# A change to a kernel

A Trainium2 kernel in raw Bass. Each change is traced through the code before it is run; then its result is given, and at the end why.

## The inputs

From the reference program:

~~~python
D_MODEL = 1024
BATCH = 1
SEQ = 1024
DEPTH = 1
MIX_WIDTH = D_MODEL
POOL_WIDTH = MIX_WIDTH // 2
SGU_WIDTH = MIX_WIDTH - POOL_WIDTH
POOL_WINDOWS = (2, 4, 8, 16)
POOL_GROUPS = len(POOL_WINDOWS)
POOL_GROUP_DIM = POOL_WIDTH // POOL_GROUPS
SGU_CHUNK = 128
SGU_HEADS = 4
SGU_HEAD_DIM = SGU_WIDTH // SGU_HEADS
IN_PROJ_WIDTH = POOL_WIDTH + 2 * SGU_WIDTH
PEER_HEADS = 8
PEER_N_KEYS = 128
PEER_N_EXPERTS = PEER_N_KEYS * PEER_N_KEYS
PEER_D_KEY = 256
PEER_HALF = PEER_D_KEY // 2
PEER_TOPK = 16
PEER_TOKEN_BLOCK = 128
N_MOD = 6
EPS = 1e-6
kernel_name = "hybrid_pool_sgu_peer_adaln"
_drawn_inputs = setup_inputs
def setup_inputs(seed: int = 0) -> dict:
    key = jax.random.key(seed)
    ks = jax.random.split(key, 20)
    f = jnp.float32
    D = D_MODEL
    L = DEPTH
    nrm = lambda k, shape, s: jax.random.normal(k, shape, f) * s
    return {
        "x": nrm(ks[0], (BATCH, SEQ, D), 1.0),
        "c": nrm(ks[1], (BATCH, D), 1.0),
        "w_ada": nrm(ks[2], (L, D, N_MOD * D), 0.5 * D ** -0.5),
        "b_ada": nrm(ks[3], (L, N_MOD * D), 0.02),
        "g_norm1": 1.0 + nrm(ks[4], (L, D), 0.05),
        "w_in": nrm(ks[5], (L, D, IN_PROJ_WIDTH), D ** -0.5),
        "w_pool": nrm(ks[6], (L, POOL_GROUPS, POOL_GROUP_DIM, POOL_GROUP_DIM), POOL_GROUP_DIM ** -0.5),
        "pool_scale": 1.0 + nrm(ks[7], (L, POOL_WIDTH), 0.1),
        "sgu_ln_g": 1.0 + nrm(ks[8], (L, SGU_WIDTH), 0.05),
        "sgu_ln_b": nrm(ks[9], (L, SGU_WIDTH), 0.02),
        "w_spatial": nrm(ks[10], (L, SGU_HEADS, SGU_CHUNK, SGU_CHUNK), SGU_CHUNK ** -0.5),
        "b_spatial": 1.0 + nrm(ks[11], (L, SGU_HEADS, SGU_CHUNK), 0.05),
        "w_out": nrm(ks[12], (L, MIX_WIDTH, D), MIX_WIDTH ** -0.5),
        "g_norm2": 1.0 + nrm(ks[13], (L, D), 0.05),
        "w_query": nrm(ks[14], (L, D, PEER_HEADS * PEER_D_KEY), D ** -0.5),
        "sub_keys": nrm(ks[15], (L, PEER_HEADS, 2, PEER_N_KEYS, PEER_HALF), PEER_HALF ** -0.5),
        "expert_down": nrm(ks[16], (L, PEER_N_EXPERTS, D), D ** -0.5),
        "expert_up": nrm(ks[17], (L, PEER_N_EXPERTS, D), PEER_HEADS ** -0.5),
        "g_final": 1.0 + nrm(ks[18], (D,), 0.05),
    }
def setup_inputs(seed=0):
    import zlib
    import numpy as np
    out = dict(_drawn_inputs(seed))
    spreads = {}
    factors = {'g_norm1': 2.98,
     'pool_scale': 2.839,
     'sgu_ln_g': 6.421,
     'sgu_ln_b': 27.971,
     'b_spatial': 4.462,
     'g_norm2': 14.271}
    for name, (base, spread) in spreads.items():
        noise = np.random.default_rng([zlib.crc32(name.encode()), seed]).standard_normal(out[name].shape)
        drawn = base * np.exp(spread * noise) if base else spread * noise
        out[name] = __import__('jax').numpy.asarray(drawn.astype(out[name].dtype))
    for name, factor in factors.items():
        out[name] = (out[name] * factor).astype(out[name].dtype)
    return out
~~~

## The kernel

This version passes the check below. Parts that the changes do not touch are left out, as marked.

~~~python
from contextlib import ExitStack
import numpy as np
import concourse.bass as bass
from concourse import mybir
F32 = mybir.dt.float32
U32 = mybir.dt.uint32
ALU = mybir.AluOpType
ACT = mybir.ActivationFunctionType
AX_X = mybir.AxisListType.X
P = 128
D = 1024
SEQ = 1024
TILES = SEQ // P
KC = D // P
HALF = 512
QUADS = 4
QROWS = P // QUADS
QCOLS = D // QUADS
POOL_WINDOWS = (2, 4, 8, 16)
GROUPS = len(POOL_WINDOWS)
HALO = max(POOL_WINDOWS)
IN_WIDTH = 3 * HALF
N_MOD = 6
SHIFT1, SCALE1, GATE1, SHIFT2, SCALE2, GATE2 = range(N_MOD)
HEADS = 8
SIDES = 2 * HEADS
KEYS = 128
TOPK = 16
SLOTS = HEADS * TOPK
EPS = 1e-6
LOWEST = -3.0e38
PAIR = 2
PAIRS = HEADS // PAIR
TURNS = TILES * PAIRS
TURN = PAIR * TOPK
GATHERS = TURN // QUADS
SIDE = KC * P + KEYS
RING_MIX = 6
RING = 8
MIX_TILES = 2
LATE_SLOT = 268
LATE_ORDER = (6, 7, 4, 5, 0, 1, 2, 3)
ADA_STAGE = (0, 1, 0, 1, 0, 0)
ADA_FILL = (1, 1, 2, 2, 3, 4)
ROOT1, FACTOR1, SCALE_H, TURN_H, COPY_H = 0, 1, 2, 3, 4
PROJECT_V, NORM_V, ROOT_V, SCALE_V = 5, 9, 10, 12
PROJECT_A, PROJECT_U, SPATIAL, COPY_A, COPY_U = 9, 13, 14, 13, 21
WINDOWS, MEANS, GATED, POOLED, COPY_Y, PROJECT_OUT, RESIDUAL = 21, 22, 23, 24, 25, 25, 34
MIX_STEPS = RESIDUAL + 1
MIX_HEAD = PROJECT_A
# ... lines 51 to 66 stand in the diff
C_IOTA = C_QUADS + P
C_OWN = C_IOTA + TOPK
C_EPS = C_OWN + QUADS
C_ALL = C_EPS + 1
def shape_constants():
# ... lines 72 to 76 left out
    out[:, C_OWN:C_OWN + QUADS] = s // QROWS == np.arange(QUADS)
# ... lines 78 to 83 left out
class Slot:
    def __init__(self, g, batch, group, column, segment):
        self.g, self.batch, self.group, self.column, self.segment = g, batch, group, column, segment
        self.tile, self.s = g // SLOTS, g % SLOTS
        self.ring = g % RING_MIX if g < LATE_SLOT else LATE_ORDER[g % RING]
        self.fill, self.before = 0, None
        self.first = self.last = self.opens = False
def slot_table():
    table, starts = [], []
    for t in range(TILES):
        for n, turns in enumerate(BATCHES[t]):
            for group in range(QUADS):
                starts.append((len(table), t, group))
                for q in turns:
                    for i in range(GATHERS):
                        x = Slot(len(table), turns, group, (group * PAIRS + q) * GATHERS + i, len(starts) - 1)
                        x.first = n == 0 and group % 2 == 0 and q == turns[0] and i == 0
                        x.last = n == len(BATCHES[t]) - 1 and q == turns[-1] and i == GATHERS - 1
                        x.opens = group == 0 and q == turns[0] and i == 0
                        table.append(x)
    fills, last = [0] * RING, [None] * RING
    for x in table:
        fills[x.ring] += 1
        x.fill, x.before = fills[x.ring], last[x.ring]
        last[x.ring] = x.g
# ... lines 109 to 117 stand in the diff
        if streamed(_e) and (_e or _b < 2):
            LOAD_OF[_e, _b] = len(LOAD_OF)
def wide_bank_uses():
    uses = [(-5, ("turn", 0, 0)), (-4, ("turn", 0, 1)), (-3, ("copy", 0, 0)), (-2, ("copy", 0, 1)), (-1, ("moved", 0))]
    for k in range(1, len(SEGMENTS)):
        uses += [(SEGMENTS[k - 1][0] + 1 + 2 * half, ("copy", k, half)) for half in range(2)]
# ... lines 124 to 130 stand in the diff
        while g in taken or g + 1 in taken:
            g += 1
        taken |= {g, g + 1}
        uses += [(g, ("moved", e))]
    uses.sort()
    return {what: n for n, (_, what) in enumerate(uses)}, {what: g for g, what in uses}
WIDE_USE, WIDE_AT = wide_bank_uses()
def build(nc, x, w_ada, b_ada, columns, w_in, w_pool, pool_scale, w_spatial_t, b_spatial, w_out, g_norm2,
          sides, experts, g_final, constants, first_constants, x1_dram, out):
    with ExitStack() as ctx:
        def sb(name, shape, dt=F32):
            return ctx.enter_context(nc.sbuf_tensor(name, shape, dt))
        def sem(name):
            return ctx.enter_context(nc.semaphore(name))
# ... lines 145 to 157 stand in the diff
        shift2 = sb("shift2", [P, D])
        scale2 = sb("scale2", [P, D])
        gate2 = sb("gate2", [P, QCOLS])
        gf = sb("gf", [P, QCOLS])
        h2_cur = sb("h2_cur", [P, D])
        h2_next = sb("h2_next", [P, D])
        y = h2_next[:, :].rearrange("p (g n) -> p g n", g=QUADS)
        gate1 = h2_next
        h2_t = sb("h2_t", [P, KC, P])
        h2_t_flat = h2_t[:, :, :].rearrange("p k t -> p (k t)")
        pool_scale_row = h2_t_flat[:, 0:HALF]
        x_buf = sb("x_buf", [P, D])
        h_buf = sb("h_buf", [P, D])
        mixed_t = h_buf[:, :].rearrange("p (k t) -> p k t", k=KC)
        h_t_flat = sb("h_t", [P, D])
        h_t = h_t_flat[:, :].rearrange("p (k t) -> p k t", k=KC)
        x1_fin = h_t_flat[:, :].rearrange("p (g n) -> p g n", g=QUADS)
        end = HALO + P
        sums_2_8 = h_t_flat[:, 0:GROUPS * end].rearrange("p (g t) -> p g t", t=end)
        sums_4_16 = h_t_flat[:, GROUPS * end:(2 * GROUPS - 1) * end].rearrange("p (g t) -> p g t", t=end)
# ... lines 178 to 180 left out
        a_t = sb("a_t", [P, GROUPS, end])
        diag = sb("diag", [P, RING, QROWS])
# ... lines 183 to 186 left out
        cand = wide[:, HALF:2 * HALF].rearrange("p (h k) -> p h k", h=PAIR)
        cand2 = wide[:, 2 * HALF:3 * HALF].rearrange("p (h k) -> p h k", h=PAIR)
        score2 = wide[:, 2 * HALF:3 * HALF].rearrange("p (b k) -> p b k", b=4)
        first_factors = wide[:, 2 * HALF:3 * HALF].rearrange("p (g t) -> p g t", g=GROUPS)
        totals = {SHIFT1: wide[:, 0:D], SCALE1: vn_u[:, :], GATE1: gate1[:, :], SHIFT2: shift2[:, :],
# ... lines 192 to 195 left out
        sel_f = sb("sel_f", [P, 2, PAIR, TOPK])
        found = sb("found", [P, 2, PAIR, TOPK])
        best = sb("best", [P, PAIR, TOPK])
# ... lines 199 to 214 left out
        quads = const[:, C_QUADS:C_QUADS + P]
# ... lines 216 to 218 left out
        eps = const[:, C_EPS:C_EPS + 1]
# ... lines 220 to 222 left out
        cols = sb("cols", [P, 5 * KC])
        b_shift1, b_scale1, g1_cols = (cols[:, i * KC:(i + 1) * KC] for i in range(3))
        ln_g, ln_b = cols[:, 3 * KC:3 * KC + GROUPS], cols[:, 3 * KC + GROUPS:4 * KC]
        c_cols = cols[:, 4 * KC:5 * KC]
        shift1 = sb("shift1", [P, KC])
        scale1 = sb("scale1", [P, KC])
        c_act = sb("c_act", [P, KC])
        stat = sb("stat", [P, 24])
# ... lines 231 to 234 left out
        sums = sb("sums", [P, 2, PAIR])
        ps_sum = ctx.enter_context(nc.psum_tensor("ps_sum", [P, QUADS, QCOLS], F32))
        ps_mod = ps_sum[:, :, :].rearrange("p g n -> p (g n)")
        ps_small = ctx.enter_context(nc.psum_tensor("ps_small", [P, HALF], F32))
        ps_s = ps_small[:, P:2 * P]
        ps_mod1 = ps_small[:, 0:2 * KC]
        ps_wide = ctx.enter_context(nc.psum_tensor("ps_wide", [P, HALF], F32))
        ps_m01 = ctx.enter_context(nc.psum_tensor("ps_m01", [P, D], F32))
        ps_m2 = ctx.enter_context(nc.psum_tensor("ps_m2", [P, HALF], F32))
        ps_m3 = ctx.enter_context(nc.psum_tensor("ps_m3", [P, HALF], F32))
        ps_v, ps_a, ps_u, ps_sgu, ps_y = ps_m2, ps_m3, ps_m01[:, 0:HALF], ps_m01[:, HALF:D], ps_m2
        ps_out = [ps_m01[:, 0:HALF], ps_m3[:, :]]
        ps_moved, ps_pair = ps_wide[:, 0:2 * TURN], ps_wide[:, 0:QUADS]
# ... lines 248 to 259 left out
        s_x1n = sem("x1_next_loaded")
        s_x1f = sem("x1_final_loaded")
        s_x1_st = sem("x1_stored")
        s_out = sem("out_stored")
# ... lines 264 to 270 stand in the diff
        s_mod1_ps = sem("mod1_columns_summed")
        s_mod_ps = sem("mod_halves_summed")
        s_mod = sem("mod_halves_ready")
        s_mod1 = sem("mod1_column_steps")
# ... lines 275 to 303 left out
        s_o = sem("out_psum_ready")
# ... lines 305 to 310 left out
        s_wide_ps = sem("wide_bank_filled")
        s_wide_sb = sem("wide_bank_copied")
        s_q = sem("side_query_psum_ready")
        s_q_sb = sem("side_query_ready")
        s_score = sem("side_score_psum_ready")
# ... lines 316 to 320 left out
        s_row = [sem(f"expert_row{r}_landed") for r in range(RING)]
        s_free = sem("ring_slots_used")
        s_dots = sem("dots_ready")
        s_gelu = sem("gelu_ready")
        s_weight = sem("weights_ready")
        s_diag = sem("diags_ready")
        s_scaled = sem("sums_scaled")
        s_added = sem("residual_added")
# ... lines 329 to 334 stand in the diff
        block = ctx.enter_context(nc.Block())
        def quarter(c):
            return slice(c * QROWS, (c + 1) * QROWS)
        def mixer_steps(g):
            return [(t, g - at) for t, at in MIX_AT.items() if 0 <= g - at < MIX_STEPS]
        def side_weights(e, b):
# ... lines 341 to 347 stand in the diff
        @block.sync
        def _(sp):
            sp.dma_start(cols[:, :], columns).then_inc(s_cols, 16)
            def load_ada(m, half):
                if m == GATE1:
                    sp.wait_ge(s_acc, 4 * half + 4)
                elif m > GATE1:
                    sp.wait_ge(s_acc, (m - 2 if m < GATE2 else SCALE2) * KC + 4 * half + 4)
                part = ada_stage[ADA_STAGE[m]][:, 4 * half:4 * half + 4, :]
                sp.dma_start(part, w_ada[m, half]).then_inc(s_ada_w[2 * ADA_STAGE[m] + half], 16)
# ... lines 358 to 364 left out
            def load_side(e, b):
                n = LOAD_OF[e, b]
                if n >= 2:
                    before = [key for key, m in LOAD_OF.items() if m == n - 2][0]
                    sp.wait_ge(s_score, 4 * before[0] + before[1] + 1)
                sp.dma_start(side_buf[n % 2], sides[4 * (e % PAIRS) + b]).then_inc(s_side[n % 2], 16)
            def load_x1_next(t):
                sp.wait_ge(s_x1_st, 16 * (t + 1))
                if t >= 2:
                    sp.wait_ge(s_out, 64 * (t - 1))
# ... lines 375 to 378 left out
            def load_x1_final(t):
                if t == 0:
                    sp.wait_ge(s_pooled, 5)
                elif t == 1:
                    sp.wait_ge(s_pooled, TILES)
                else:
# ... lines 385 to 394 stand in the diff
            load_ada(SHIFT1, 1)
            load_ada(SCALE1, 0)
            load_ada(SCALE1, 1)
            sp.dma_start(w_sp_t[:, :], w_spatial_t).then_inc(s_small, 16)
# ... lines 399 to 408 left out
            for m in (GATE1, SHIFT2, SCALE2):
                sp.dma_start(totals[m][0:1, :], b_ada[m * D:(m + 1) * D].unsqueeze(0)).then_inc(s_b_ada, 16)
# ... lines 411 to 419 left out
            for c in range(QUADS):
                at = GATE2 * D + c * QCOLS
                sp.dma_start(gate2[quarter(c), :], b_ada[at:at + QCOLS].partition_broadcast(QROWS)).then_inc(s_gate2_b, 16)
                sp.dma_start(gf[quarter(c), :],
                             g_final[c * QCOLS:(c + 1) * QCOLS].partition_broadcast(QROWS)).then_inc(s_gf, 16)
            sp.wait_ge(s_acc, (SHIFT2 + 1) * KC)
            for b in range(2):
                load_side(0, b)
            for b in range(2, 4):
                sp.dma_start(ring[FIRST_SIDES[b]][:, 0:SIDE], sides[b]).then_inc(s_side0, 16)
# ... lines 430 to 438 left out
            for g in range(TILES * SLOTS):
                t, s = g // SLOTS, g % SLOTS
                for tile, at in MIX_AT.items():
                    if g == at + RESIDUAL:
                        store_x1(tile)
                        if tile + 1 < TILES:
                            load_x(tile + 1)
                    if tile == 4 and g == at + MEANS + 1:
                        load_x1_final(0)
                    if tile == TILES - 1 and g == at + POOLED + 1:
                        load_x1_final(1)
                if g - 4 in SIDE_AT and SIDE_AT[g - 4] in LOAD_OF:
                    n = LOAD_OF[SIDE_AT[g - 4]] + 2
                    if n in follows:
                        load_side(*follows[n])
                if t and s == ADD_SLOT + 1 and t >= MIX_TILES:
                    load_x1_final(t)
                if t and s == NORM_SLOT + END_LATER[t] + 1:
# ... lines 457 to 468 stand in the diff
            for row in (gate1, shift2, scale2):
                nc.gpsimd.memset(row[:, :], 0.0).then_inc(s_zero, 1)
            pool.wait_ge(s_acc, N_MOD * KC)
            for x in TABLE:
                if x.opens:
                    pool.wait_ge(s_placed, x.tile * PAIRS + x.batch[-1] + 1)
                if x.g == LATE_SLOT:
# ... lines 476 to 481 stand in the diff
                    ring[x.ring], None, experts,
                    bass.IndirectOffsetOnAxis(ap=rows_flat[:, x.column:x.column + 1], axis=0),
                ).then_inc(s_row[x.ring], 16)
        @block.tensor
        def _(pe):
            def columns_of(m):
                pe.wait_ge(s_acc, KC * (m + 1))
                for k in range(KC):
                    last = nc.tensor.matmul(ps_mod1[:, m * KC + k:m * KC + k + 1],
                                            totals[m][:, k * P:(k + 1) * P], ones[:, 0:1], start=True, stop=True)
                last.then_inc(s_mod1_ps, 1)
            def mod_rows(m):
                pe.wait_ge(s_acc, KC * (m + 1))
                for n in range(2):
                    part = slice(n * HALF, (n + 1) * HALF)
                    if m > GATE1:
                        pe.wait_ge(s_mod, 2 * (min(m, SCALE2 + 1) - GATE1) - 1 + n)
                    nc.tensor.matmul(ps_mod[:, part], ones, totals[m][:, part], start=True, stop=True).then_inc(s_mod_ps, 1)
            def mixer(n, t):
                if n == TURN_H:
# ... lines 502 to 504 left out
                    for k in range(KC):
# ... lines 506 to 508 left out
                if PROJECT_V <= n < PROJECT_V + 4:
# ... lines 510 to 517 left out
                    if k0 == 0 and t == 5:
                        pe.wait_ge(s_ssq3, QUADS)
                    for k in (k0, k0 + 1):
                        last = nc.tensor.matmul(ps_v[:, :], h_t[:, k, :], w_in_sb[:, 0, k, :],
                                                start=(k == 0), stop=(k == KC - 1))
# ... lines 523 to 544 left out
                if n == SPATIAL:
# ... lines 546 to 548 left out
                    for g in range(GROUPS):
                        part = slice(g * P, (g + 1) * P)
                        last = nc.tensor.matmul(ps_sgu[:, part], vn[:, part], w_sp_t[:, part], start=True, stop=True)
                    last.then_inc(s_sgu, 1)
                if n == POOLED:
# ... lines 554 to 556 left out
                    for g in range(GROUPS):
                        part = slice(g * P, (g + 1) * P)
# ... lines 559 to 561 left out
                if PROJECT_OUT <= n < PROJECT_OUT + 8:
                    part, half, pair = (n - PROJECT_OUT) // 4, (n - PROJECT_OUT) // 2 % 2, (n - PROJECT_OUT) % 2
# ... lines 564 to 574 left out
                    for i in (2 * pair, 2 * pair + 1):
                        k = (1 - part) * GROUPS + i
                        last = nc.tensor.matmul(ps_out[half], mixed_t[:, k, :],
                                                w_out_sb[:, k, half * HALF:(half + 1) * HALF],
                                                start=(part == 0 and i == 0), stop=(part == 1 and i == GROUPS - 1))
                    if n == PROJECT_OUT + 7:
                        last.then_inc(s_o, 1)
            def turn_h2(t, half):
                source, use = h2_next if t else h2_cur, WIDE_USE["turn", t, half]
                pe.wait_ge(s_h2, t + 1)
                if use:
                    pe.wait_ge(s_wide_sb, use)
# ... lines 587 to 590 left out
                last.then_inc(s_wide_ps, 1)
            def spread_h2(k, half):
                start, t, group = SEGMENTS[k]
                source, use = h2_next if t and start % SLOTS == 0 else h2_cur, WIDE_USE["copy", k, half]
                pe.wait_ge(s_h2, t + 1)
                if t and start % SLOTS:
                    pe.wait_ge(s_h2c, t)
                pe.wait_ge(s_wide_sb, use)
                nc.tensor.matmul(ps_wide[:, :], quads[quarter(group), :],
                                 source[quarter(group), half * HALF:(half + 1) * HALF],
                                 start=True, stop=True).then_inc(s_wide_ps, 1)
            def query(e, b, half):
                n = 4 * e + b
                w_q, _ = side_weights(e, b)
                if half == 0:
                    pe.wait_ge(s_wide_sb, WIDE_USE["turn", e // PAIRS, 1] + 1)
                    if n in FIRST_SIDES:
                        pe.wait_ge(s_side0, 32)
# ... lines 609 to 615 stand in the diff
                        pe.wait_ge(s_q_sb, n - 1)
                    elif n == 1:
                        pe.wait_ge(s_x1, 1)
                    else:
                        pe.wait_ge(s_ymix, 1)
                for k in range(4 * half, 4 * half + 4):
                    last = nc.tensor.matmul(ps_query(n), w_q[:, k, :], h2_t[:, k, :],
                                            start=(k == 0), stop=(k == KC - 1))
                if half:
                    last.then_inc(s_q, 1)
            def scores(e, b):
                n = 4 * e + b
                _, keys = side_weights(e, b)
# ... lines 629 to 633 left out
                nc.tensor.matmul(ps_s, q_t[:, n % 2, :], keys, start=True, stop=True).then_inc(s_score, 1)
            def move_choices(e):
                pe.wait_ge(s_route, ROUTE_STEPS * (e + 1))
                pe.wait_ge(s_wide_sb, WIDE_USE["moved", e])
                own = chosen_own[:, :, :].rearrange("p g (e i j) -> p j (g e) i", e=2, j=QUADS)
                for j in range(QUADS):
                    last = nc.tensor.matmul(ps_moved[quarter(j), :], quad_rows, own[:, j, :, :], start=True, stop=True)
                last.then_inc(s_wide_ps, 1)
            def add_expert(x):
                if x.s == 0 and x.tile:
                    pe.wait_ge(s_scaled, x.tile)
                if x.g == 0:
                    pe.wait_ge(s_gate2, 1)
                pe.wait_ge(s_diag, x.g + 1)
                for c in range(QUADS):
                    last = nc.tensor.matmul(ps_sum[quarter(c), x.group, :], diag[:, x.ring, :],
# ... lines 650 to 659 stand in the diff
            pe.wait_ge(s_ones, 1)
            pe.wait_ge(s_const, 16)
            mixer(TURN_H, 0)
            columns_of(SHIFT1)
# ... lines 664 to 699 left out
            for x in TABLE:
# ... lines 701 to 703 left out
                for what, at in WIDE_AT.items():
                    if x.g == at and what[0] == "copy":
                        spread_h2(*what[1:])
                for what, at in WIDE_AT.items():
                    if x.g == at and what[0] == "turn":
                        turn_h2(*what[1:])
                if x.g in SIDE_AT:
                    query(*SIDE_AT[x.g], 0)
                if x.g - 1 in SIDE_AT:
                    query(*SIDE_AT[x.g - 1], 1)
                if x.g - 3 in SIDE_AT:
                    scores(*SIDE_AT[x.g - 3])
                for what, at in WIDE_AT.items():
                    if x.g == at and what[0] == "moved":
# ... lines 718 to 724 stand in the diff
            nc.scalar.activation(c_act[:, :], c_cols, ACT.Silu).then_inc(s_cact, 1)
            act.wait_ge(s_const, 16)
            def mixer(n, t):
                if n == ROOT1:
# ... lines 729 to 733 left out
                    nc.scalar.activation(h_buf[:, :], x_buf[:, :], ACT.Square, accum_out=stat[:, 0:1]).then_inc(s_ssq1, 1)
                    act.wait_ge(s_ssq1, 2 * t + 1)
                    nc.scalar.activation(stat[:, 1:2], stat[:, 0:1], ACT.Sqrt, bias=eps,
                                         scale=1.0 / D).then_inc(s_ssq1, 1)
                if n == SCALE_H:
                    act.wait_ge(s_rms1, t + 1)
                    nc.scalar.mul(h_buf[:, :], x_buf[:, :], stat[:, 2:3]).then_inc(s_h, 1)
                if n in (COPY_H, COPY_H + 1):
# ... lines 742 to 745 left out
                    if t == 5:
                        act.wait_ge(s_added, 1)
                    half = n - COPY_H
                    act.wait_ge(s_tr, 2 * t + half + 1)
                    for k in range(4 * half, 4 * half + 4):
                        last = nc.scalar.activation(h_t[:, k, :], ps_m01[:, k * P:(k + 1) * P], ACT.Identity,
                                                    bias=shift1[:, k:k + 1], scale=scale1[:, k:k + 1])
                    last.then_inc(s_ht, 1)
                if n == ROOT_V:
                    act.wait_ge(s_ln, 3 * t + 2)
                    nc.scalar.activation(stat[:, 6:7], v_mean_var[:, 1:2], ACT.Sqrt, bias=eps).then_inc(s_v_root, 1)
                if n == COPY_A:
# ... lines 758 to 760 left out
                    nc.scalar.copy(a_t[:, :, HALO:end],
# ... lines 762 to 775 left out
            def root2(t):
                act.wait_ge(s_stats2, 3 * (t + 1))
                nc.scalar.activation(stat[:, 4:5], stat[:, 3:4], ACT.Sqrt, bias=eps).then_inc(s_root2, 1)
            def copy_h2_t(t, half):
                if t:
                    act.wait_ge(s_q, 4 * PAIRS * t)
                act.wait_ge(s_wide_ps, WIDE_USE["turn", t, half] + 1)
                nc.scalar.copy(h2_t_flat[:, half * HALF:(half + 1) * HALF], ps_wide[:, :]).then_inc(s_wide_sb, 1)
            def copy_spread(k, half):
                if k >= 2:
                    act.wait_ge(s_dots, SEGMENTS[k - 1][0])
                act.wait_ge(s_wide_ps, WIDE_USE["copy", k, half] + 1)
                nc.scalar.copy(h2_spread[k % 2][:, half * HALF:(half + 1) * HALF], ps_wide[:, :]).then_inc(s_wide_sb, 1)
            def copy_query(e, b):
                n = 4 * e + b
                act.wait_ge(s_q, n + 1)
                if n >= 2:
                    act.wait_ge(s_score, n - 1)
                nc.scalar.copy(q_t[:, n % 2, :], ps_query(n)).then_inc(s_q_sb, 1)
            def copy_score(e, b):
                act.wait_ge(s_score, 4 * e + b + 1)
# ... lines 797 to 802 left out
            def expert_weight(x):
# ... lines 804 to 806 left out
                if x.opens:
                    act.wait_ge(s_wide_sb, WIDE_USE["moved", x.tile * PAIRS + x.batch[-1]] + 1)
                act.wait_ge(s_dots, x.g + 1)
                nc.scalar.activation(act_out[:, s:s + 1], act_in[:, s:s + 1], ACT.Gelu).then_inc(s_gelu, 1)
                act.wait_ge(s_gelu, x.g + 1)
                nc.scalar.mul(weight[:, s:s + 1], gate_flat[:, x.column:x.column + 1],
                              act_out[:, s:s + 1]).then_inc(s_weight, 1)
                act.wait_ge(s_weight, x.g + 1)
# ... lines 815 to 830 stand in the diff
            mixer(COPY_Y, 0)
            copy_mod(SHIFT2)
            root2(0)
            copy_mod(SCALE2)
# ... lines 835 to 853 left out
            for x in TABLE:
# ... lines 855 to 857 left out
                for what, at in WIDE_AT.items():
                    if x.g - 1 == at and what[0] == "copy":
                        copy_spread(*what[1:])
                for what, at in WIDE_AT.items():
                    if x.g - 1 == at and what[0] == "turn":
                        copy_h2_t(*what[1:])
                if x.tile + 1 < TILES and x.s == PREP_AT[x.tile] + ROOT2:
                    root2(x.tile + 1)
                if x.g - 2 in SIDE_AT:
                    copy_query(*SIDE_AT[x.g - 2])
                if x.g - 4 in SIDE_AT:
                    copy_score(*SIDE_AT[x.g - 4])
                if x.g - EXP_SLOT in ROUTE_AT:
                    exp_logits(ROUTE_AT.index(x.g - EXP_SLOT))
                if x.tile and x.s == SQUARE_SLOT + END_LATER[x.tile]:
# ... lines 873 to 880 stand in the diff
            dve.wait_ge(s_cact, 1)
            def sum_ada(m, halves=(0, 1)):
                stage, total, base = ada_stage[ADA_STAGE[m]], totals[m], KC * m
                rows = m in (GATE1, SHIFT2, SCALE2)
                for half in halves:
                    dve.wait_ge(s_ada_w[2 * ADA_STAGE[m] + half], 16 * ADA_FILL[m])
                    for k in range(4 * half, 4 * half + 4):
# ... lines 888 to 894 left out
                        else:
                            if k:
                                dve.wait_ge(s_acc, base + k)
                            step = nc.vector.scalar_tensor_tensor(out=total, in0=stage[:, k, :],
                                                                  scalar=c_act[:, k:k + 1], in1=total,
                                                                  op0=ALU.mult, op1=ALU.add)
                        step.then_inc(s_acc, 1)
            def mod1_columns():
                dve.wait_ge(s_mod1_ps, 2)
                nc.vector.tensor_tensor(shift1[:, :], ps_mod1[:, 0:KC], b_shift1, ALU.add).then_inc(s_mod1, 1)
                nc.vector.tensor_tensor(scale1[:, :], ps_mod1[:, KC:2 * KC], b_scale1, ALU.add).then_inc(s_mod1, 1)
                dve.wait_ge(s_mod1, 2)
                nc.vector.scalar_tensor_tensor(out=scale1[:, :], in0=scale1[:, :], scalar=1.0, in1=g1_cols,
                                               op0=ALU.add, op1=ALU.mult).then_inc(s_mod1, 1)
            def small_weights():
# ... lines 910 to 912 left out
                nc.vector.tensor_tensor(w_sp_v, w_sp_v, tril_t.unsqueeze(1).to_broadcast([P, GROUPS, P]),
# ... lines 914 to 922 left out
            def scale_w_out(n):
                dve.wait_ge(s_o, 1)
                dve.wait_ge(s_mod, 2)
                part = w_out_sb[:, 2 * n:2 * n + 2, :]
# ... lines 927 to 935 left out
            def pool_windows(t):
# ... lines 937 to 943 left out
                nc.vector.tensor_tensor(sums_2_8[:, :, 1:end], a_t[:, :, 1:end], a_t[:, :, 0:end - 1],
                                        ALU.add).then_inc(s_windows, 1)
                dve.wait_ge(s_windows, base + 1)
                nc.vector.tensor_tensor(sums_4_16[:, :, 3:end], sums_2_8[:, 1:GROUPS, 3:end],
                                        sums_2_8[:, 1:GROUPS, 1:end - 2], ALU.add).then_inc(s_windows, 1)
                dve.wait_ge(s_windows, base + 2)
                nc.vector.tensor_tensor(sums_2_8[:, 2:GROUPS, 7:end], sums_4_16[:, 1:GROUPS - 1, 7:end],
                                        sums_4_16[:, 1:GROUPS - 1, 3:end - 4], ALU.add).then_inc(s_windows, 1)
                dve.wait_ge(s_windows, base + 3)
                nc.vector.tensor_tensor(sums_4_16[:, 2:3, 15:end], sums_2_8[:, 3:4, 15:end],
                                        sums_2_8[:, 3:4, 7:end - 8], ALU.add).then_inc(s_windows, 1)
            def pool_means(t):
# ... lines 956 to 973 left out
                if t < TILES - 1:
                    nc.vector.tensor_copy(a_t[:, :, 0:HALO], a_t[:, :, P:end]).then_inc(s_halo, 1)
            def residual(t):
                dve.wait_ge(s_o, t + 1)
                if t == 0:
                    dve.wait_ge(s_mod, 2)
                    for half in range(2):
                        part = slice(half * HALF, (half + 1) * HALF)
# ... lines 982 to 984 left out
                    nc.vector.tensor_tensor(h_buf[:, :], h_buf[:, :], x_buf[:, :], ALU.add).then_inc(s_x1, 1)
                    return
                for half in range(2):
                    part = slice(half * HALF, (half + 1) * HALF)
                    last = nc.vector.tensor_tensor(h_buf[:, part], ps_out[half], x_buf[:, part], ALU.add)
                last.then_inc(s_x1, 1)
            def mixer(n, t):
                if n == FACTOR1:
                    dve.wait_ge(s_ssq1, 2 * (t + 1))
                    nc.vector.reciprocal(stat[:, 2:3], stat[:, 1:2]).then_inc(s_rms1, 1)
# ... lines 995 to 999 left out
                if n == SCALE_V:
                    dve.wait_ge(s_v_root, t + 1)
                    nc.vector.reciprocal(stat[:, 7:8], stat[:, 6:7]).then_inc(s_ln, 1)
# ... lines 1003 to 1013 left out
                if n == GATED:
# ... lines 1015 to 1025 left out
                    nc.vector.tensor_tensor(h_buf[:, HALF:D], h_buf[:, HALF:D], u_t, ALU.mult).then_inc(s_mixed, 1)
                if n == RESIDUAL:
                    residual(t)
            def stats2(t):
# ... lines 1030 to 1040 left out
                nc.vector.scalar_tensor_tensor(out=stat[:, 3:4], in0=h2_mean_var[:, 0:1], scalar=h2_mean_var[:, 0:1],
                                               in1=h2_mean_var[:, 1:2], op0=ALU.mult, op1=ALU.add).then_inc(s_stats2, 1)
            def norm2(t):
                source, target = (h2_next, h2_next) if t else (h_buf, h2_cur)
                dve.wait_ge(s_root2, t + 1)
                nc.vector.reciprocal(stat[:, 5:6], stat[:, 4:5]).then_inc(s_norm2, 1)
# ... lines 1047 to 1050 left out
                nc.vector.tensor_tensor(target[:, :], target[:, :], shift2[:, :], ALU.add).then_inc(s_h2, 1)
            def route_step(n, e):
# ... lines 1053 to 1113 left out
                elif n == 13:
                    for e2, onehot in enumerate((cand, cand2)):
                        last = nc.vector.tensor_reduce(
                            found[:, e2, :, :].rearrange("p h k -> p (h k)"),
                            onehot[:, :, :].rearrange("p h (k a) -> p (h k) a", a=TOPK), AX_X, ALU.add)
                elif n == ROWS_STEP:
                    last = nc.vector.scalar_tensor_tensor(
                        out=chosen[:, 0, :],
                        in0=found[:, 0, :, :].rearrange("p h k -> p (h k)"), scalar=float(KEYS),
                        in1=found[:, 1, :, :].rearrange("p h k -> p (h k)"), op0=ALU.mult, op1=ALU.add)
                elif n == SUM_STEP:
                    dve.wait_ge(s_exp, e + 1)
                    last = nc.vector.tensor_reduce(sums[:, 0, :], exp_v, AX_X, ALU.add)
                elif n == SUM_STEP + 1:
                    last = nc.vector.reciprocal(sums[:, 1, :], sums[:, 0, :])
                elif n == GATE_STEP:
                    last = nc.vector.tensor_tensor(
                        chosen[:, 1, :].rearrange("p (h k) -> p h k", h=PAIR), exp_v,
                        sums[:, 1, :].unsqueeze(2).to_broadcast([P, PAIR, TOPK]), ALU.mult)
                elif n == SPREAD_STEP:
                    both = chosen[:, :, :].rearrange("p e s -> p (e s)")
                    last = nc.vector.tensor_tensor(
                        chosen_own[:, :, :], both.unsqueeze(1).to_broadcast([P, QUADS, 2 * TURN]),
                        own_group.unsqueeze(2).to_broadcast([P, QUADS, 2 * TURN]), ALU.mult)
                last.then_inc(s_route, 1)
            def place_choices(e):
                dve.wait_ge(s_wide_ps, WIDE_USE["moved", e] + 1)
                moved = ps_moved.rearrange("p (g e i) -> p e g i", g=QUADS, e=2)
                columns = slice(e % PAIRS * GATHERS, (e % PAIRS + 1) * GATHERS)
                nc.vector.tensor_copy(expert_rows[:, :, columns], moved[:, 0, :, :]).then_inc(s_placed, 1)
                nc.vector.tensor_copy(gate[:, :, columns], moved[:, 1, :, :]).then_inc(s_wide_sb, 1)
            def dot(x):
                dve.wait_ge(s_row[x.ring], 16 * x.fill)
                if x.g == SEGMENTS[x.segment][0]:
                    dve.wait_ge(s_wide_sb, WIDE_USE["copy", x.segment, 1] + 1)
                down = ring[x.ring][:, 0:D]
                nc.vector.tensor_tensor_reduce(down, down, h2_spread[x.segment % 2], 1.0, 0.0, ALU.mult, ALU.add,
                                               act_in[:, x.g % TURN:x.g % TURN + 1]).then_inc(s_dots, 1)
            def take_h2(t):
                dve.wait_ge(s_h2, t + 1)
# ... lines 1154 to 1178 stand in the diff
            sum_ada(SHIFT1, (0,))
            mixer(FACTOR1, 0)
            sum_ada(SHIFT1, (1,))
            sum_ada(SCALE1)
# ... lines 1183 to 1192 left out
            mixer(RESIDUAL, 0)
# ... lines 1194 to 1197 left out
            nc.vector.scalar_tensor_tensor(out=scale2[:, :], in0=scale2[:, :], scalar=1.0, in1=h2_cur[:, :],
                                           op0=ALU.add, op1=ALU.mult).then_inc(s_gain2, 1)
# ... lines 1200 to 1208 left out
            for x in TABLE:
                dot(x)
                if x.tile and x.s == SCALE_SLOT:
                    scale_sums(x.tile - 1)
                if x.tile and x.s == ADD_SLOT + END_LATER[x.tile]:
                    add_residual2(x.tile - 1)
                if x.tile and x.s == NORM_SLOT + END_LATER[x.tile]:
                    normalize(x.tile - 1)
# ... lines 1217 to 1220 left out
                if x.tile + 1 < TILES and x.s == PREP_AT[x.tile] + STATS2:
                    stats2(x.tile + 1)
                if x.tile + 1 < TILES and x.s == PREP_AT[x.tile] + NORM2:
                    norm2(x.tile + 1)
                for e in range(1, TURNS):
                    n = x.g - ROUTE_AT[e]
                    if 0 <= n < ROUTE_STEPS:
                        route_step(n, e)
                    if x.g - 1 == WIDE_AT["moved", e]:
# ... lines 1230 to 1238 stand in the diff
    from concourse.bass_utils import run_bass_kernel_spmd
    rows = np.ascontiguousarray
    def as_columns(v):
        return np.asarray(v).reshape(-1, P).T
    b_rows = np.asarray(b_ada).reshape(N_MOD, D)
    query_sides = np.transpose(np.asarray(w_query)[0].reshape(KC, P, SIDES, P), (2, 1, 0, 3)).reshape(SIDES, P, KC * P)
    key_sides = np.transpose(np.asarray(sub_keys)[0].reshape(SIDES, KEYS, P), (0, 2, 1))
    arrays = {
        "x": rows(x),
        "w_ada": rows(np.transpose(np.asarray(w_ada)[0].reshape(P, 2, 4, N_MOD, D), (3, 1, 0, 2, 4))),
        "b_ada": rows(b_ada).reshape(-1),
        "columns": rows(np.concatenate([
            as_columns(b_rows[SHIFT1]), as_columns(b_rows[SCALE1]), as_columns(g_norm1), as_columns(sgu_ln_g),
            as_columns(sgu_ln_b), np.asarray(c).reshape(P, KC)], axis=1)),
        "w_in": rows(np.transpose(np.asarray(w_in)[0].reshape(KC, P, 3, HALF)[:, :, [2, 0, 1], :], (2, 1, 0, 3))),
# ... lines 1254 to 1256 left out
        "w_out": rows(np.transpose(np.asarray(w_out)[0].reshape(KC, P, D), (1, 0, 2))),
        "g_norm2": rows(g_norm2).reshape(-1),
        "sides": np.concatenate([query_sides, key_sides], axis=2),
# ... lines 1260 to 1265 left out
    x1_dram = nc.dram_tensor("x1_scratch", (TILES, P, D), F32).ap()
    out = nc.dram_tensor("out", (1, SEQ, D), F32, kind="ExternalOutput").ap()
# ... lines 1268 to 1270 left out
~~~

## The check

Each version is built for the chip and then run in the instruction-level simulator with its race detector on. The run must end, and the outputs must be finite and agree with the reference within bounds. A version can fail by a data race, a semaphore race, a deadlock, NaN or inf, wrong values, a read of memory that it has not written, or a refusal by the build. The simulator fills memory that was never written with NaN and refuses most reads of bytes that still belong to an earlier tile.

## Change 1, to the kernel above

~~~diff
--- before.py
+++ after.py
@@ -51,16 +51,22 @@
 MIX_AT = {1: -MIX_HEAD, 2: 31, 3: 70, 4: 109, 5: 150, 6: 190, 7: 230}
 SCALE_W_SLOTS = (3, 6, 9, 12)
 STATS2, ROOT2, NORM2, TURN_H2, COPY_H2 = 0, 1, 2, 3, 4
-PREP_AT = [45, 36] + [24] * (TILES - 2)
+PREP_AT = [45, 36, 28] + [24] * (TILES - 3)
 SCALE_SLOT, ADD_SLOT, SQUARE_SLOT, PAIR_SUM_SLOT, ROOT_SLOT, NORM_SLOT = 0, 3, 5, 7, 9, 11
 END_LATER = [0, 10] + [0] * (TILES - 2)
+SPLIT_SLOT = SLOTS * TILES - PAIR * PAIR * GATHERS
+SPLIT_SCALE, SPLIT_ADD, SPLIT_SQUARE, SPLIT_PAIR, SPLIT_ROOT, SPLIT_NORM = 1, 3, 5, 7, 9, 11
+ENDS = [(t, 0, QUADS) for t in range(TILES - 1)] + [(TILES - 1, 0, 2), (TILES - 1, 2, QUADS)]
 ROWS_STEP, SUM_STEP, GATE_STEP, SPREAD_STEP = 14, 15, 17, 18
 ROUTE_STEPS = 19
 EXP_SLOT, MOVE_SLOT = 11, 19
 SIDES_BEFORE = (20, 15, 10, 5)
+SIDES_CLOSE = (17, 13, 9, 5)
 ROUTE_AT = [None, 2, 28, 50, 74, 98]
 for _t in range(1, TILES):
     ROUTE_AT += [SLOTS * _t + s for s in (2, 28, 68, 94)][:2 if _t == TILES - 1 else 4]
+HELD_FROM = 11
+ROUTE_AT[HELD_FROM] = 289
 BATCHES = [((0,), (1,), (2,), (3,))] + [((0, 1), (2, 3))] * (TILES - 1)
 C_IDENT = 0
 C_QUADS = C_IDENT + P
@@ -109,9 +115,11 @@
     return table, starts
 TABLE, SEGMENTS = slot_table()
 FIRST_SIDES = {2: 4, 3: 5}
-SIDE_AT = {(ROUTE_AT[e] - SIDES_BEFORE[b]): (e, b) for e in range(2, TURNS) for b in range(4)}
+SIDE_AT = {(ROUTE_AT[e] - (SIDES_CLOSE if e == HELD_FROM else SIDES_BEFORE)[b]): (e, b)
+           for e in range(2, TURNS) for b in range(4)}
+assert len(SIDE_AT) == 4 * (TURNS - 2)
 def streamed(e):
-    return e // PAIRS <= MIX_TILES or e % PAIRS == 0
+    return e < HELD_FROM
 LOAD_OF = {}
 for _e in range(TURNS):
     for _b in range(4):
@@ -124,7 +132,7 @@
     for t in range(1, TILES):
         uses += [(SLOTS * (t - 1) + PREP_AT[t - 1] + TURN_H2 + 2 * half, ("turn", t, half)) for half in range(2)]
         uses += [(SLOTS * t + PAIR_SUM_SLOT + END_LATER[t], ("pair", t - 1))]
-    uses += [(SLOTS * TILES, ("pair", TILES - 1))]
+    uses += [(SPLIT_SLOT + SPLIT_PAIR, ("pair", TILES - 1)), (SLOTS * TILES, ("pair", TILES))]
     taken = {g + i for g, _ in uses for i in range(2)}
     for e in range(1, TURNS):
         g = ROUTE_AT[e] + MOVE_SLOT
@@ -145,13 +153,12 @@
         weights = sb("weights", [P, KC * (IN_WIDTH + D)])
         w_in_sb = weights[:, 0:KC * IN_WIDTH].rearrange("p (b k n) -> p b k n", b=3, k=KC)
         w_out_sb = weights[:, KC * IN_WIDTH:].rearrange("p (k n) -> p k n", k=KC)
-        held = [weights[:, n * SIDE:(n + 1) * SIDE] for n in range(4 * (PAIRS - 1))]
-        late = weights[:, KC * (IN_WIDTH + D) - (RING - RING_MIX) * 2 * D:]
+        held = [weights[:, n * SIDE:(n + 1) * SIDE] for n in range(SIDES)]
         work = sb("work", [P, RING_MIX * 2 * D + 2 * SIDE + 2 * D])
         ada_stage = [work[:, i * KC * D:(i + 1) * KC * D].rearrange("p (k n) -> p k n", k=KC) for i in range(2)]
         ring = [work[:, r * 2 * D:(r + 1) * 2 * D] for r in range(RING_MIX)]
-        ring += [late[:, (r - RING_MIX) * 2 * D:(r - RING_MIX + 1) * 2 * D] for r in range(RING_MIX, RING)]
         at_sides = RING_MIX * 2 * D
+        ring += [weights[:, SIDES * SIDE:SIDES * SIDE + 2 * D], work[:, at_sides:at_sides + 2 * D]]
         side_buf = [work[:, at_sides + i * SIDE:at_sides + (i + 1) * SIDE] for i in range(2)]
         at_spread = at_sides + 2 * SIDE
         h2_spread = [work[:, at_spread + i * D:at_spread + (i + 1) * D] for i in range(2)]
@@ -264,7 +271,7 @@
         s_side = [sem(f"side_buffer{i}_loaded") for i in range(2)]
         s_side0 = sem("first_sides_in_ring_loaded")
         s_zero = sem("rows_cleared")
-        s_held = sem("sides_held")
+        s_held = [sem("first_three_turns_sides_held"), sem("last_turns_sides_held")]
         s_cact = sem("c_act_ready")
         s_ones = sem("ones_ready")
         s_acc = sem("ada_sum_steps")
@@ -329,6 +336,7 @@
         s_ssq3 = sem("final_squares_ready")
         s_rms3 = sem("final_factor_ready")
         s_final = sem("y_ready")
+        s_spare = sem("spare_root_taken")
         x_v = x.rearrange("b (t p) d -> (b t) p d", p=P)
         out_v = out.rearrange("b (t g k) (c n) -> (b t) c k g n", g=QUADS, k=QROWS, c=QUADS)
         x1_rows = x1_dram.rearrange("t (g k) (c n) -> t c k g n", g=QUADS, c=QUADS)
@@ -341,7 +349,7 @@
             if (e, b) in LOAD_OF:
                 buf = side_buf[LOAD_OF[e, b] % 2]
             else:
-                buf = held[4 * (e % PAIRS - 1) + b] if e else ring[FIRST_SIDES[b]]
+                buf = held[4 * (e % PAIRS) + b] if e else ring[FIRST_SIDES[b]]
             return buf[:, 0:KC * P].rearrange("p (k n) -> p k n", k=KC), buf[:, KC * P:SIDE]
         def ps_query(n):
             return (ps_m2, ps_m3)[n % 2][:, 0:P] if n < 4 else ps_small[:, 0:P]
@@ -385,10 +393,11 @@
                     sp.wait_ge(s_added, t)
                 for c in range(QUADS):
                     sp.dma_start(x1_fin[quarter(c), :, :], x1_rows[t, c]).then_inc(s_x1f, 16)
-            def store_out(t):
-                sp.wait_ge(s_final, t + 1)
+            def store_out(n):
+                t, first, end = ENDS[n]
+                sp.wait_ge(s_final, n + 1)
                 for c in range(QUADS):
-                    sp.dma_start(out_v[t, c], y[quarter(c), :, :]).then_inc(s_out, 16)
+                    sp.dma_start(out_v[t, c][:, first:end, :], y[quarter(c), first:end, :]).then_inc(s_out, 16)
             sp.dma_start(const[:, :], constants).then_inc(s_const, 16)
             load_x(0)
             load_ada(SHIFT1, 0)
@@ -457,12 +466,15 @@
                     store_out(t - 1)
                 if t + 1 < TILES and s == PREP_AT[t] - 8:
                     load_x1_next(t + 1)
-                if g == LATE_SLOT + 1:
-                    sp.wait_ge(s_o, TILES)
-                    for n in range(4 * (PAIRS - 1)):
-                        sp.dma_start(held[n], sides[4 + n]).then_inc(s_held, 16)
-            store_out(TILES - 1)
-            sp.wait_ge(s_out, 64 * TILES)
+                    if tile == TILES - 1 and g == at + RESIDUAL:
+                        sp.wait_ge(s_o, TILES)
+                        for q in (PAIRS - 1, 0, 1, 2):
+                            for n in range(4 * q, 4 * q + 4):
+                                sp.dma_start(held[n], sides[n]).then_inc(s_held[q == PAIRS - 1], 16)
+                if g == SPLIT_SLOT + SPLIT_NORM + 1:
+                    store_out(TILES - 1)
+            store_out(TILES)
+            sp.wait_ge(s_out, 64 * (TILES + 1))
         @block.gpsimd
         def _(pool):
             nc.gpsimd.memset(a_t[:, :, 0:HALO], 0.0).then_inc(s_halo0, 1)
@@ -476,6 +488,8 @@
                     pool.wait_ge(s_o, TILES)
                 if x.before is not None:
                     pool.wait_ge(s_free, x.before + 1)
+                elif x.ring == RING - 1:
+                    pool.wait_ge(s_score, 4 * HELD_FROM)
                 elif x.ring in FIRST_SIDES.values():
                     pool.wait_ge(s_score, 4)
                 nc.gpsimd.indirect_dma_start(
@@ -609,7 +623,8 @@
                     elif streamed(e):
                         pe.wait_ge(s_side[LOAD_OF[e, b] % 2], 16 * (LOAD_OF[e, b] // 2 + 1))
                     else:
-                        pe.wait_ge(s_held, 16 * 4 * (PAIRS - 1))
+                        last_turn = e % PAIRS == PAIRS - 1
+                        pe.wait_ge(s_held[last_turn], 16 * 4 * (1 if last_turn else PAIRS - 1))
                     if n >= 4:
                         pe.wait_ge(s_score_sb, n)
                     elif n >= 2:
@@ -650,10 +665,12 @@
                                             ring[x.ring][:, D + c * QCOLS:D + (c + 1) * QCOLS],
                                             start=x.first, stop=x.last, skip_group_check=True)
                 last.then_inc(s_free, 1)
-            def pair_sum(t):
-                pe.wait_ge(s_ssq3, QUADS * (t + 1))
-                pe.wait_ge(s_wide_sb, WIDE_USE["pair", t])
-                nc.tensor.matmul(ps_pair, quads, stat[:, 8:12], start=True, stop=True).then_inc(s_wide_ps, 1)
+            def pair_sum(n):
+                t, first, end = ENDS[n]
+                pe.wait_ge(s_ssq3, QUADS * t + end)
+                pe.wait_ge(s_wide_sb, WIDE_USE["pair", n])
+                nc.tensor.matmul(ps_pair[:, first:end], quads, stat[:, 8 + first:8 + end],
+                                 start=True, stop=True).then_inc(s_wide_ps, 1)
             def side(e, b):
                 query(e, b, 0)
                 query(e, b, 1)
@@ -718,7 +735,9 @@
                         move_choices(what[1])
                 if x.tile and x.s == PAIR_SUM_SLOT + END_LATER[x.tile]:
                     pair_sum(x.tile - 1)
-            pair_sum(TILES - 1)
+                if x.g == SPLIT_SLOT + SPLIT_PAIR:
+                    pair_sum(TILES - 1)
+            pair_sum(TILES)
         @block.scalar
         def _(act):
             act.wait_ge(s_cols, 16)
@@ -815,16 +834,19 @@
                 if x.before is not None:
                     act.wait_ge(s_free, x.before + 1)
                 nc.scalar.mul(diag[:, x.ring, :], quad_rows, weight[:, s:s + 1]).then_inc(s_diag, 1)
-            def square3(t):
-                act.wait_ge(s_added, t + 1)
-                for g in range(QUADS):
+            def square3(n):
+                t, first, end = ENDS[n]
+                act.wait_ge(s_added, n + 1)
+                for g in range(first, end):
                     if t or g:
                         act.wait_ge(s_ssq3, QUADS * t + g)
                     nc.scalar.activation(ps_m2[:, 0:QCOLS], y[:, g, :], ACT.Square,
                                          accum_out=stat[:, 8 + g:9 + g]).then_inc(s_ssq3, 1)
-            def root3(t):
-                act.wait_ge(s_wide_ps, WIDE_USE["pair", t] + 1)
-                nc.scalar.activation(stat[:, 12:16], ps_pair, ACT.Sqrt, bias=eps, scale=1.0 / D).then_inc(s_wide_sb, 1)
+            def root3(n):
+                _, first, end = ENDS[n]
+                act.wait_ge(s_wide_ps, WIDE_USE["pair", n] + 1)
+                nc.scalar.activation(stat[:, 12 + first:12 + end], ps_pair[:, first:end], ACT.Sqrt, bias=eps,
+                                     scale=1.0 / D).then_inc(s_wide_sb, 1)
             for n in range(COPY_Y):
                 mixer(n, 0)
             copy_mod(GATE1)
@@ -873,8 +895,14 @@
                     square3(x.tile - 1)
                 if x.tile and x.s == ROOT_SLOT + END_LATER[x.tile]:
                     root3(x.tile - 1)
-            square3(TILES - 1)
-            root3(TILES - 1)
+                if x.g == SPLIT_SLOT + SPLIT_SQUARE:
+                    square3(TILES - 1)
+                if x.g == SPLIT_SLOT + SPLIT_ROOT:
+                    root3(TILES - 1)
+            act.wait_ge(s_ssq3, QUADS * (TILES - 1) + 2)
+            nc.scalar.activation(stat[:, 20:21], eps, ACT.Sqrt, bias=eps).then_inc(s_spare, 1)
+            square3(TILES)
+            root3(TILES)
         @block.vector
         def _(dve):
             nc.vector.memset(ones, 1.0).then_inc(s_ones, 1)
@@ -1154,25 +1182,30 @@
                 dve.wait_ge(s_wide_ps, max(WIDE_USE["copy", k, 1] + 1 for k in range(len(SEGMENTS))
                                            if SEGMENTS[k][0] <= t * SLOTS))
                 nc.vector.tensor_copy(h2_cur[:, :], h2_next[:, :]).then_inc(s_h2c, 1)
-            def scale_sums(t):
-                dve.wait_ge(s_free, SLOTS * (t + 1))
+            def scale_sums(n):
+                t, first, end = ENDS[n]
+                dve.wait_ge(s_free, SLOTS * (t + 1) if end == QUADS else SPLIT_SLOT)
                 if t + 1 < TILES:
                     dve.wait_ge(s_h2c, t + 1)
-                elif t:
+                else:
                     dve.wait_ge(s_out, 64 * t)
-                nc.vector.tensor_tensor(y, ps_sum[:, :, :], gate2[:, :].unsqueeze(1).to_broadcast([P, QUADS, QCOLS]),
+                nc.vector.tensor_tensor(y[:, first:end, :], ps_sum[:, first:end, :],
+                                        gate2[:, :].unsqueeze(1).to_broadcast([P, end - first, QCOLS]),
                                         ALU.mult).then_inc(s_scaled, 1)
-            def add_residual2(t):
-                dve.wait_ge(s_scaled, t + 1)
+            def add_residual2(n):
+                t, first, end = ENDS[n]
+                dve.wait_ge(s_scaled, n + 1)
                 dve.wait_ge(s_x1f, 64 * (t + 1))
-                nc.vector.tensor_tensor(y, y, x1_fin, ALU.add).then_inc(s_added, 1)
-            def normalize(t):
-                dve.wait_ge(s_wide_sb, WIDE_USE["pair", t] + 1)
-                nc.vector.reciprocal(stat[:, 16:20], stat[:, 12:16]).then_inc(s_rms3, 1)
-                dve.wait_ge(s_rms3, t + 1)
-                if t == 0:
+                part = y[:, first:end, :]
+                nc.vector.tensor_tensor(part, part, x1_fin[:, first:end, :], ALU.add).then_inc(s_added, 1)
+            def normalize(n):
+                _, first, end = ENDS[n]
+                dve.wait_ge(s_wide_sb, WIDE_USE["pair", n] + 1)
+                nc.vector.reciprocal(stat[:, 16 + first:16 + end], stat[:, 12 + first:12 + end]).then_inc(s_rms3, 1)
+                dve.wait_ge(s_rms3, n + 1)
+                if n == 0:
                     dve.wait_ge(s_gf, 64)
-                for g in range(QUADS):
+                for g in range(first, end):
                     last = nc.vector.scalar_tensor_tensor(out=y[:, g, :], in0=y[:, g, :], scalar=stat[:, 16 + g:17 + g],
                                                           in1=gf[:, :], op0=ALU.mult, op1=ALU.mult)
                 last.then_inc(s_final, 1)
@@ -1230,9 +1263,15 @@
                         place_choices(e)
                 if x.tile + 1 < TILES and x.s == SLOTS - 1:
                     take_h2(x.tile + 1)
-            scale_sums(TILES - 1)
-            add_residual2(TILES - 1)
-            normalize(TILES - 1)
+                if x.g == SPLIT_SLOT + SPLIT_SCALE:
+                    scale_sums(TILES - 1)
+                if x.g == SPLIT_SLOT + SPLIT_ADD:
+                    add_residual2(TILES - 1)
+                if x.g == SPLIT_SLOT + SPLIT_NORM:
+                    normalize(TILES - 1)
+            scale_sums(TILES)
+            add_residual2(TILES)
+            normalize(TILES)
 def kernel(x, c, w_ada, b_ada, g_norm1, w_in, w_pool, pool_scale, sgu_ln_g, sgu_ln_b, w_spatial, b_spatial,
            w_out, g_norm2, w_query, sub_keys, expert_down, expert_up, g_final):
     import concourse.bacc as bacc
~~~

### Trace

1. The diff, hunk by hunk.
- Schedule constants: PREP_AT[2] goes from 24 to 28; SPLIT_SLOT, the SPLIT_ offsets and ENDS are new; HELD_FROM = 11; ROUTE_AT[11] = 289; SIDES_CLOSE is new.
- SIDE_AT and `streamed`: sides stream only for e < 11, and the key count is asserted.
- `wide_bank_uses`: an extra "pair" use.
- Buffers: held grows to 16 sides; ring[6] sits at the end of `weights`, ring[7] over `side_buf`.
- Semaphores: s_held becomes a pair, s_spare is new.
- `side_weights`: the held index loses its -1.
- Sync: `store_out` by ENDS; the held-side loads move to another place and condition; a store is added at the split.
- Pool: a wait on s_score before ring[7].
- PE: `query` waits on one of two s_held; `pair_sum` takes ranges.
- ACT: `square3` and `root3` take ranges; a spare Sqrt is added.
- DVE: `scale_sums`, `add_residual2` and `normalize` take ranges, with the split calls.

2. Space. SIDE = 8*128+128 = 1152. Sixteen sides take 18432 floats. `weights` has 8*2560 = 20480, leaving 2048 = 2*D, exactly ring[6]. ring[7] takes 2048 of the 2304 floats of the two side buffers. No growth in SBUF; both slices are in range.

3. ROUTE_AT. The indices 0..5 are the first list; tile 1 gives 130, 156, 196, 222 (e 6..9); tile 2 gives 258, 284, 324, 350 (e 10..13); so ROUTE_AT[11] moves 284 to 289. Its sides come at 289-17 = 272, 276, 280, 284. Side e=10 is at 238, 243, 248, 253 and e=12 at 304..319. No key coincides, so the assertion holds with 120 keys.

4. Is ring[7] written while a side buffer is still read? LATE_ORDER gives g=268..271 rings 0..3, g=272 ring 6, g=273 ring 7. At 273 `x.before` is None, and the new branch waits `s_score, 4 * HELD_FROM` = 44, the scores of turns 0..10. The 44th score is (10,3), issued by PE at g=256. It is an engine-attached increment of the last reader, and all 42 streamed loads had landed before their queries. Closed by that wait, and PE reaches 256 without slot 273.

5. Is ring[6] safe? The pool queue passes `pool.wait_ge(s_o, TILES)` at LATE_SLOT = 268, before slot 272. The last matmul over w_out for tile 7 carries that increment, at 230+25+7 = 262. Those bytes are no longer read.

6. Held indices. For e=11, e % 4 = 3, so held[12..15] with sides[12..15]; `load_side` uses `sides[4 * (e % PAIRS) + b]`, so the mapping agrees. `s_held[q == PAIRS - 1]` is index 1 for q=3, with 4*16 = 64; index 0 gets 12*16 = 192. `query` asks 64 and 192. The counts agree, provided the loads are issued.

7. Are they issued? The new lines stand thus:
`if t + 1 < TILES and s == PREP_AT[t] - 8:` at 16 columns,
`load_x1_next(t + 1)` at 20,
`if tile == TILES - 1 and g == at + RESIDUAL:` also at 20.
The removed `if g == LATE_SLOT + 1:` stood at 16. So the new test lies inside the body of the PREP_AT condition and not in `for tile, at in MIX_AT.items()`, whose body ended earlier. The names `tile` and `at` still exist: they hold the last pair, 7 and 230, at every trip, so Python does not complain.

8. The combined condition, by hand. The inner test needs g = 230+34 = 264, which is t=2, s=264-256 = 8. The outer test at t=2 needs s = PREP_AT[2]-8 = 28-8 = 20, g=276. First trip g=37 (t=0, 45-8): inner asks 264, false. Next g=128+28 = 156: false. Then 276: false. Last outer pass t=6, s=16, g=784: false. At g=264 itself the outer test is false, since 8 is not 20. No trip satisfies both, so none of the sixteen `dma_start(held[n], sides[n])` instructions is emitted.

9. Could something else raise s_held? The old loads at LATE_SLOT+1 are removed, and the printed code has no other increment of either semaphore. Both stay 0.

10. The reader. PE at g=272 runs `query(11, 0, 0)`. (11, 0) is not in LOAD_OF, n=44 is not in FIRST_SIDES, and `streamed(11)` is false, so the else branch runs: `pe.wait_ge(s_held[last_turn], 16 * 4 * ...)` with last_turn true, value 64. The value never arrives. PE stops there; s_free no longer advances, so the gathers, the dots and the expert weights run dry. The debugging page of the Trainium skill names an unsatisfiable semaphore wait as a usual cause of a hang.

11. Could another failure come before g=272? Streamed e=10 uses loads 38..41, each after the score two loads earlier, through `sp.wait_ge(s_score, 4 * before[0] + before[1] + 1)`. The pool branch for rings 4 and 5 keeps its s_score wait of 4. PREP_AT[0] and [1] are unchanged, so the earlier wide-bank order near tiles 0 and 1 stays. ROUTE_AT[11] acts from 272 onward only. No printed line before it opens a race.

12. Remaining places. With PREP_AT[2] = 28 the h2 turns fall at 287 and 289, and a segment copy also at 289 (288+1). "copy" sorts before "turn", and PE and ACT both handle copy first, so the order agrees. SPLIT_SLOT = 1024-32 = 992; the slots from 992 are groups 2 and 3 of the last batch, so at 992 groups 0 and 1 are complete, and `scale_sums(7)` waits s_free 992. ps_sum is two banks, groups 0-1 in the first and 2-3 in the second, so DVE reads a different bank from the one PE writes. `s_out` totals 64*9 = 576, with nine stores of four DMAs.

13. Weighing. The split end and the ring overlays are closed by their waits. One fault is certain on every schedule: the held-side loads sit under two conditions that never meet, and PE at slot 272 waits for 64 on a semaphore that stays 0. The forecast is a hang, found when the simulator stops.

Verdict before the run: it deadlocks (chance of passing: 3 in 100).

### Result

The version deadlocked.

~~~text
DeadlockException: Deadlock detected!
simulate(): machine quiescent with 18 timeline(s) still parked — deadlock:
  core 0 I-1458: parked on SemWait { wait: SyncWait { sync_type: semaphore, id: 189, ant_name: Some("ring_slots_used"), wait_mode: sem_ge_imm, wait_value: Some(274), wait_reg: None }, receive_overhead_ns: 8 }
  core 0 I-15842: parked on SemWait { wait: SyncWait { sync_type: semaphore, id: 171, ant_name: Some("wide_bank_filled"), wait_mode: sem_ge_imm, wait_value: Some(71), wait_reg: None }, receive_overhead_ns: 8 }
  core 0 I-23968: parked on SemWait { wait: SyncWait { sync_type: semaphore, id: 171, ant_name: Some("wide_bank_filled"), wait_mode: sem_ge_imm, wait_value: Some(73), wait_reg: None }, receive_overhead_ns: 7 }
  core 0 I-250: parked on SemWait { wait: SyncWait { sync_type: semaphore, id: 195, ant_name: Some("residual_added"), wait_mode: sem_ge_imm, wait_value: Some(3), wait_reg: None }, receive_overhead_ns: 0 }
[cut]
~~~

## Trying a fix

Steps 7 to 10 hold. In the cut message, `residual_added` at 3 matches sync in `load_x1_final(3)`, past slot 264 with nothing loaded. `ring_slots_used` at 274 is slot 281's wait for slot 273; `add_expert(272)` likely preceded PE's wait on `s_held[1]`.

~~~diff
--- before.py
+++ after.py
@@ -467,9 +467,9 @@
                 if t + 1 < TILES and s == PREP_AT[t] - 8:
                     load_x1_next(t + 1)
-                    if tile == TILES - 1 and g == at + RESIDUAL:
-                        sp.wait_ge(s_o, TILES)
-                        for q in (PAIRS - 1, 0, 1, 2):
-                            for n in range(4 * q, 4 * q + 4):
-                                sp.dma_start(held[n], sides[n]).then_inc(s_held[q == PAIRS - 1], 16)
+                if g == MIX_AT[TILES - 1] + RESIDUAL:
+                    sp.wait_ge(s_o, TILES)
+                    for q in (PAIRS - 1, 0, 1, 2):
+                        for n in range(4 * q, 4 * q + 4):
+                            sp.dma_start(held[n], sides[n]).then_inc(s_held[q == PAIRS - 1], 16)
                 if g == SPLIT_SLOT + SPLIT_NORM + 1:
                     store_out(TILES - 1)
~~~

The block now runs once, at g = 264, outside the `PREP_AT` condition. Its wait for `s_o` at 8 is met by PE at slot 262, before the query at 272, and covers the last reads of the mixer weights. The counts become 64 and 192, as `query` asks. The remaining risk is whatever the hang hid: the ring overlays, the shifted schedule of tile 2 and the split end. Their printed waits count out, so passing is likely. Chance of passing: 86 in 100.

The patched version passed the check.

The run confirms that issuing the held-side loads at slot 264 is enough for the check; the patched version was not run on a chip. The patch cures the fault: the counts reach 64 and 192, with no added wait and no part of the change given up. The lines that place `add_expert` in the tensor engine's loop are left out, but the first parked wait bears out that `add_expert(272)` came before the wait on `s_held[1]`: slot 280 needs `ring_slots_used` at 273, and it was passed before slot 281 parked at 274.

## Why change 1 failed

The rule comes from the code: a wait for at least a count passes only if increments that reach the count are issued, and an instruction under two Python conditions that never hold together is never emitted. Before the change `if g == LATE_SLOT + 1:` stood alone at the level of the slot loop, so it fired at slot 269. A chip would hang too (not run).

The trace in hindsight. Steps 7 and 8 decided it, and steps 9 and 10 carried it to the waiting query. The recount agrees: sides of turn 11 at 272, 276, 280, 284; loads 38..41; 18432 + 2048 = 20480; split at 992; 576 = 64 * 9. The patched version carries the ring overlays and the split end unchanged, so the check has no objection to them, as steps 4, 5 and 12 expected. Step 9 spoke of printed lines only; the deadlock, and the pass once the loads are issued, agree with it.

To carry over. When a block of loads is moved in a slot loop, check which `if` or `for` its new indentation puts it under, and run the combined condition with real slot numbers; variables left from a finished loop keep the last pair and raise no Python error.
